# A change to a kernel

A Trainium2 kernel in Tile for eight cores. Each change is traced through the code before it is run; then its result is given, and at the end why.

## The inputs

From the reference program:

~~~python
D_MODEL = 2048
BATCH = 1
SEQ = 256
DEPTH = 2
N_MIXERS = 2
N_SSM_LAYERS = (DEPTH + 1) // 2
N_ATTN_LAYERS = DEPTH // 2
SSM_EXPAND = 2
D_INNER = SSM_EXPAND * D_MODEL
SSM_HEAD_DIM = 64
SSM_HEADS = D_INNER // SSM_HEAD_DIM
SSM_GROUPS = 8
SSM_STATE = 128
CONV_WIDTH = 4
CHUNK = 128
CONV_DIM = D_INNER + 2 * SSM_GROUPS * SSM_STATE
IN_PROJ_DIM = D_INNER + CONV_DIM + SSM_HEADS
ATTN_GROUPS = ((128, 1), (512, 4), (2048, 16))
N_ATTN_GROUPS = len(ATTN_GROUPS)
HEADS_PER_GROUP = 16
ATTN_HEAD_DIM = 64
ATTN_WIDTH = HEADS_PER_GROUP * ATTN_HEAD_DIM
QKV_DIM = 3 * N_ATTN_GROUPS * ATTN_WIDTH
D_FF = 4 * D_MODEL
EPS = 1e-5
kernel_name = "hybrid_ssd_dilated_alibi_trunk"
_drawn_inputs = setup_float32
def setup_float32(seed: int = 0) -> dict:
    key = jax.random.key(0)
    ks = jax.random.split(key, 20)
    f32 = jnp.float32
    nS, nA, L = N_SSM_LAYERS, N_ATTN_LAYERS, DEPTH
    def normal(k, shape, scale):
        return jax.random.normal(k, shape, f32) * scale
    x = jax.random.normal(ks[0], (BATCH, SEQ, D_MODEL), f32)
    norm_mix = 1.0 + normal(ks[1], (L, D_MODEL), 0.02)
    norm_mlp = 1.0 + normal(ks[2], (L, D_MODEL), 0.02)
    ssm_w_in = normal(ks[3], (nS, D_MODEL, IN_PROJ_DIM), D_MODEL ** -0.5)
    ssm_conv_w = normal(ks[4], (nS, CONV_WIDTH, CONV_DIM), CONV_WIDTH ** -0.5)
    ssm_conv_b = normal(ks[5], (nS, CONV_DIM), 0.02)
    dt0 = jnp.exp(jax.random.uniform(ks[6], (nS, SSM_HEADS), f32,
                                     math.log(1e-3), math.log(1e-1)))
    ssm_dt_bias = dt0 + jnp.log(-jnp.expm1(-dt0))
    ssm_a_log = jnp.log(jax.random.uniform(ks[7], (nS, SSM_HEADS), f32, 1.0, 16.0))
    ssm_d = 1.0 + normal(ks[8], (nS, SSM_HEADS), 0.02)
    ssm_norm_w = 1.0 + normal(ks[9], (nS, D_INNER), 0.02)
    ssm_w_out = normal(ks[10], (nS, D_INNER, D_MODEL), D_INNER ** -0.5)
    attn_w_qkv = normal(ks[11], (nA, D_MODEL, QKV_DIM), D_MODEL ** -0.5)
    attn_w_o = normal(ks[12], (nA, ATTN_WIDTH, D_MODEL), ATTN_WIDTH ** -0.5)
    mlp_w1 = normal(ks[13], (L, D_MODEL, D_FF), D_MODEL ** -0.5)
    mlp_w2 = normal(ks[14], (L, D_FF, D_MODEL), D_FF ** -0.5)
    final_norm = 1.0 + normal(ks[15], (D_MODEL,), 0.02)
    return {"x": x, "norm_mix": norm_mix, "norm_mlp": norm_mlp,
            "ssm_w_in": ssm_w_in, "ssm_conv_w": ssm_conv_w, "ssm_conv_b": ssm_conv_b,
            "ssm_dt_bias": ssm_dt_bias, "ssm_a_log": ssm_a_log, "ssm_d": ssm_d,
            "ssm_norm_w": ssm_norm_w, "ssm_w_out": ssm_w_out,
            "attn_w_qkv": attn_w_qkv, "attn_w_o": attn_w_o,
            "mlp_w1": mlp_w1, "mlp_w2": mlp_w2, "final_norm": final_norm}
def setup_float32(seed=0):
    import zlib
    import numpy as np
    out = dict(_drawn_inputs(seed))
    spreads = {}
    factors = {'norm_mlp': 2.763, 'ssm_d': 5.63, 'ssm_norm_w': 3.545, 'final_norm': 2.749}
    for name, (base, spread) in spreads.items():
        noise = np.random.default_rng([zlib.crc32(name.encode()), seed]).standard_normal(out[name].shape)
        drawn = base * np.exp(spread * noise) if base else spread * noise
        out[name] = __import__('jax').numpy.asarray(drawn.astype(out[name].dtype))
    for name, factor in factors.items():
        out[name] = (out[name] * factor).astype(out[name].dtype)
    return out
def setup_inputs():
    return {k: jnp.asarray(v).astype(jnp.bfloat16) for k, v in setup_float32(0).items()}
~~~

## The kernel

This version passes the check below. Parts that the changes do not touch are left out, as marked.

~~~python
import numpy as np
import ml_dtypes
from concourse import mybir, bass
from concourse.replica_groups import get_hbm_peer
BF = mybir.dt.bfloat16
F32 = mybir.dt.float32
I32 = mybir.dt.int32
ACT = mybir.ActivationFunctionType
ALU = mybir.AluOpType
AX = mybir.AxisListType
CORES = ("core_a", "core_b", "hbm")
EPS = 1e-5
NEG = -1e30
DEPTH = 3
def input_shard_spec():
    return {
        "ssm_w_out": (None, CORES, None),
        "attn_w_o": (None, CORES, None),
        "mlp_w1": (None, None, CORES),
        "mlp_w2": (None, CORES, None),
    }
def _consts():
    expand = np.zeros((8, 512))
    for c in range(512):
        expand[c // 64, c] = 1
    n = 48
    sl = np.exp2(-8.0 * np.arange(1, n + 1) / n).reshape(3, 16)
    slopes = np.stack([np.concatenate([sl[:, 2 * c], sl[:, 2 * c + 1]]) for c in range(8)])
    b = lambda a: np.ascontiguousarray(a.astype(ml_dtypes.bfloat16))
    return b(expand), np.ascontiguousarray(slopes.astype(np.float32))
def kernel(tc, ins, outs):
    nc = tc.nc
    PS = bass.MemoryType.PSUM
# ... lines 34 to 37 left out
    with ExitStack() as es:
        P = es.enter_context(tc.tile_pool(name="p", bufs=1))
        W = es.enter_context(tc.tile_pool(name="w", bufs=1))
        T = es.enter_context(tc.tile_pool(name="t", bufs=2))
        ACC = es.enter_context(tc.tile_pool(name="acc", bufs=6, space=PS))
        SM = es.enter_context(tc.tile_pool(name="sm", bufs=2, space=PS))
        es.enter_context(nc.allow_low_precision("bf16 kernel"))
        ET = mybir.EngineType
        es.enter_context(tc.manual_schedule(engines={ET.PE, ET.Activation, ET.DVE, ET.SP}))
        def acc(shape, dt=F32, nm="acc"):
            return ACC.tile(shape, dt, name=nm, tag="acc")
        def sm(shape, dt=F32, nm="sm"):
            return SM.tile(shape, dt, name=nm, tag="sm")
        xf = []
        for h in range(2):
            t = W.tile([128, 2048], BF, name=f"xf{h}", tag=f"w2_3_{h}")
            xf.append(t)
        aq = nc.scalar
        dist = P.tile([128, 256], I32, name="dist")
        nc.gpsimd.iota(dist[:], [[-1, 256]], base=128, channel_multiplier=1)
        rows = lambda ap: ap.rearrange("(m p) -> m p", p=128)
        vn = P.tile([128, 128], BF, name="vn")
        vec = P.tile([128, 128], BF, name="vec")
        vec0 = P.tile([128, 128], BF, name="vec0")
# ... lines 62 to 64 left out
        epst = P.tile([128, 1], F32, name="epst")
        nc.vector.memset(epst[:], EPS)
        cm = P.tile([128, 528], BF, name="cm")
# ... lines 68 to 71 left out
        ident, uincl, lstrict, meanm, sel = (cm[:, 0:128], cm[:, 128:256], cm[:, 256:384], cm[:, 384:512], cm[:, 512:528])
        d128 = dist[:, 0:128]
        nc.vector.memset(meanm, 1.0 / 2048)
        nc.vector.tensor_scalar(ident, d128, 128.0, None, op0=ALU.is_equal)
# ... lines 76 to 78 left out
        warm = P.tile([128, 1], F32, name="warm")
        nc.scalar.activation(warm[:], epst[:], ACT.Abs_reciprocal_sqrt)
        expd = P.tile([8, 512], BF, name="expd")
        hv = P.tile([128, 16], BF, name="hv")
# ... lines 83 to 92 left out
        dsk = P.tile([8, 1], BF, name="dsk")
        nc.gpsimd.dma_start(out=dsk[:], in_=ins["ssm_d"][0, bass.ds(pidg * 8, 8)].rearrange("(p o) -> p o", o=1))
        win = ins["ssm_w_in"]
        chain = []
        gate = []
        def wload(out, in_, depth=DEPTH):
            d = nc.sync.dma_start(out=out, in_=in_)
            while gate:
                tc.add_manual_dep(d.ins, gate.pop().ins.name,
                                  mybir.DependencyInfo(mybir.DependencyClass.Sync, mybir.DependencyReason.DATA), reason="after exchange")
            if len(chain) >= depth:
                tc.add_manual_dep(d.ins, chain[-depth].ins.name,
                                  mybir.DependencyInfo(mybir.DependencyClass.Sync, mybir.DependencyReason.DATA), reason="queue depth")
            chain.append(d)
        def wtile(tag, shape):
            return W.tile(shape, BF, name=tag, tag=tag)
        def kview(ap):
            return ap.rearrange("(k p) c -> p k c", p=128)
        nc.sync.dma_start(out=xf[1][:], in_=ins["x"][0, 128:256, :])
        wx = []
        for q in range(4):
            t = wtile(f"s{q}", [128, 4, 512])
            wload(out=t[:], in_=kview(win[0, q * 512:(q + 1) * 512, bass.ds(pid * 512 + 4096, 512)]))
            wx.append(t)
        wdt = wtile("wdt", [128, 16, 8])
        wload(out=wdt[:], in_=kview(win[0, :, bass.ds(pid * 8 + 10240, 8)]))
        wbc = []
        par = pid % 2
        for b in range(2):
            t = wtile(f"bc{b}", [128, 8, 256])
            wload(out=t[:], in_=kview(win[0, b * 1024:(b + 1) * 1024, bass.ds(pid * 128 + par * 896 + 8192, 256)]))
            wbc.append(t)
        xo = W.tile([32, 2048], BF, name="xo", tag="w2_2_1")
        nc.sync.dma_start(out=xo[:], in_=ins["x"][0].rearrange("(h t) f -> h t f", h=2)[:, bass.ds(pid * 16, 16), :])
        wz = []
        for q in range(4):
            t = wtile(f"s{4 + q}", [128, 4, 512])
            wload(out=t[:], in_=kview(win[0, q * 512:(q + 1) * 512, bass.ds(pid * 512, 512)]))
            wz.append(t)
        wout = []
        for n in range(4):
            t = wtile(f"wo{n}", [128, 4, 512])
            wload(out=t[:], in_=kview(ins["ssm_w_out"][0, :, n * 512:(n + 1) * 512]))
            wout.append(t)
        def wpart(t, src, n):
            m = t[:].shape[1] // n
            for i in range(n):
                wload(out=t[:, i * m:(i + 1) * m], in_=kview(src[i * m * 128:(i + 1) * m * 128]), depth=4)
                yield 1
        def load_mlp(l, w1, w2):
            for fh in range(2):
                for q in range(4):
                    t = w1[fh][q] = wtile(f"w1_{fh}_{q}", [128, 4, 512])
                    yield from wpart(t, ins["mlp_w1"][l, q * 512:(q + 1) * 512, fh * 512:(fh + 1) * 512], 2)
            for n in range(4):
                for q in range(2):
                    t = w2[n][q] = wtile(f"w2_{n}_{q}", [128, 4, 512])
                    yield from wpart(t, ins["mlp_w2"][l, q * 512:(q + 1) * 512, n * 512:(n + 1) * 512], 2)
        rsb = [P.tile([128, 2048], BF, name=f"rsb{h}") for h in range(2)]
        agb = [P.tile([128, 8, 256], BF, name=f"agb{h}") for h in range(2)]
        rbc = P.tile([128, 2, 2, 128], BF, name="rbc")
        snd = P.tile([128, 2, 2, 128], BF, name="snd")
# ... lines 155 to 157 left out
        def do_ag(h, src):
            s = sems.pop(0)
            inc = cc.remote_dma_broadcast_einops(agb[h][:], src[:], remote_sem=s, repeat="R p f -> S p R f")
            cc.wait_inc(s, inc, acquire=[agb[h][:]])
        def do_rsp(h, c0, c1, src):
            s = sems.pop(0)
            cs = slice(c0, c1)
            inc = cc.remote_dma_broadcast_einops(rsb[h][:, cs], src[:, cs], remote_sem=s, rearrange="R (S a) f -> S (R a) f")
            cc.wait_inc(s, inc, acquire=[rsb[h][:, cs]])
        def do_rs2(h, c, src):
            do_rsp(h, c * 1024, (c + 1) * 1024, src)
        def do_rs(h, src):
            s = sems.pop(0)
            inc = cc.remote_dma_broadcast_einops(rsb[h][:], src[:], remote_sem=s, rearrange="R (S a) f -> S (R a) f")
            cc.wait_inc(s, inc, acquire=[rsb[h][:]])
        def rsqrt(out, ms, scale):
            nc.scalar.activation(out, ms, ACT.Abs_reciprocal_sqrt, scale=scale, bias=epst[:])
        dgx = []
        def xin(h):
            jk = T.tile([128, 2048], BF, name="jk", tag="y4", bufs=2)
            ss = T.tile([128, 4], F32, name="ss")
            for c in range(2):
                ca, cb = c * 1024, c * 1024 + 512
                nc.scalar.activation(jk[:, ca:ca + 512], xf[h][:, ca:ca + 512], ACT.Square, accum_out=ss[:, 2 * c:2 * c + 1])
                nc.vector.scalar_tensor_tensor(jk[:, cb:cb + 512], xf[h][:, cb:cb + 512], 1.0, xf[h][:, cb:cb + 512],
                                               op0=ALU.mult, op1=ALU.mult, accum_out=ss[:, 2 * c + 1:2 * c + 2])
            st = T.tile([128, 1], F32, name="st")
            nc.vector.tensor_reduce(st[:], ss[:], axis=AX.X, op=ALU.add)
            r0 = T.tile([128, 1], F32, name="r0")
            rsqrt(r0[:], st[:], 1.0 / 2048)
            d = T.tile([128, 128], BF, name="dgx")
            nc.vector.tensor_scalar(d[:], ident, r0[:], 2048.0, op0=ALU.mult, op1=ALU.mult)
            dgx.append((d, r0))
        def preload(func):
            nc.scalar.activation(warm[:], epst[:], func)
        def xtrans(h):
            pts = []
            for i in range(4):
                pt = acc([128, 4, 128], nm="pt")
                for k in range(4):
                    c = i * 4 + k
                    nc.tensor.matmul(pt[:, k], lhsT=xf[h][:, c * 128:(c + 1) * 128], rhs=ident, start=True, stop=True)
                pts.append(pt)
                if h == 0 and i == 1:
                    pv = sm([128, 32], F32, "pv")
                    nc.tensor.matmul(pv[:], lhsT=vn[0:32, :], rhs=cm[0:32, 0:32], start=True, stop=True)
                    nc.vector.tensor_copy(vt[:, 0:32], pv[:])
            for i, pt in enumerate(pts):
                dst = agb[h][:].rearrange("p a b -> p (a b)")[:, i * 512:(i + 1) * 512].rearrange("p (k t) -> p k t", k=4)
                if i % 2 == 0:
                    nc.vector.tensor_tensor(dst, pt[:], vt[:, i * 4:i * 4 + 4].unsqueeze(2).broadcast_to([128, 4, 128]), op=ALU.mult)
                else:
                    for k in range(4):
                        nc.scalar.activation(dst[:, k], pt[:, k], ACT.Copy, scale=vt[:, i * 4 + k:i * 4 + k + 1])
        rb = P.tile([128, 2, 128], F32, name="rb")
        def xr(h):
            prb = sm([128, 128], F32, "prb")
            nc.tensor.matmul(prb[:], lhsT=meanm, rhs=dgx[h][0][:], start=True, stop=True)
            nc.vector.tensor_copy(rb[:, h], prb[:])
        def rbb(h, n):
            return rb[:, h].unsqueeze(1).broadcast_to([128, n, 128])
        def warmup(n):
            pw_ = sm([128, 128], F32, "pwarm")
            for _ in range(n):
                nc.tensor.matmul(pw_[:], lhsT=vec0[:], rhs=vec0[:], start=True, stop=True)
        vt = P.tile([128, 128], F32, name="vt")
        warmup(26)
# ... lines 225 to 228 left out
        xT = P.tile([128, 2, 16, 16], F32, name="xT")
        def xown():
            px = acc([128, 16, 32], nm="px")
            for m in range(16):
                nc.tensor.matmul(px[:, m, :], lhsT=xo[:, m * 128:(m + 1) * 128], rhs=cm[0:32, 0:32], start=True, stop=True)
            for h in range(2):
                nc.vector.tensor_copy(xT[:, h], px[:, :, h * 16:(h + 1) * 16])
        NS = [None, None]
        LAST = [None, None]
        def norm1q(h, dve=False):
            sq = T.tile([128, 16, 16], BF, name="sq", tag=f"sq{h}", bufs=1)
            if dve:
                nc.vector.tensor_tensor(sq[:], xT[:, h], xT[:, h], op=ALU.mult)
            else:
                nc.scalar.activation(sq[:], xT[:, h], ACT.Square)
            NS[h] = [sq, None]
        def norm1g(h, g0):
            gx = T.tile([128, 16, 16], F32, name="gx", tag=f"gx{h}", bufs=1)
            nc.vector.tensor_tensor(gx[:], xT[:, h], vt[:, g0:g0 + 16].unsqueeze(2).broadcast_to([128, 16, 16]), op=ALU.mult)
            NS[h][1] = gx
        def norm1s(h):
            sq, _ = NS[h]
            sqs = T.tile([128, 16], BF, name="sqs", tag=f"sqs{h}", bufs=1)
            nc.vector.tensor_reduce(sqs[:], sq[:].rearrange("p m t -> p t m"), axis=AX.X, op=ALU.add)
            NS[h][0] = sqs
        def norm2(h):
            sqs, gx = NS[h]
            pst = sm([128, 16], F32, "pst")
            sqs = sqs if isinstance(sqs, list) else [sqs[:]]
            for i, q in enumerate(sqs):
                nc.tensor.matmul(pst[:], lhsT=meanm, rhs=q, start=i == 0, stop=i == len(sqs) - 1)
            r = T.tile([128, 16], F32, name="r", tag=f"r{h}")
            rsqrt(r[:], pst[:], 1.0)
            hm = T.tile([128, 256], BF, name="hm", tag=f"hm{h}", bufs=1)
            LAST[0] = nc.vector.tensor_tensor(hm[:].rearrange("p (m t) -> p m t", m=16), gx[:], r[:].unsqueeze(1).broadcast_to([128, 16, 16]), op=ALU.mult)
            return hm
        def hk0(h, k):
            return agb[h][:].rearrange("p a b -> p (a b)")[:, k * 128:(k + 1) * 128]
        def hk(h, k):
            return agb[h][:, :, k * 16:(k + 1) * 16]
        ngA = P.tile([128, 8], F32, name="ngA")
        dch = P.tile([128, 4], F32, name="dch")
        dgD = P.tile([128, 4, 128], BF, name="dgD")
        dgW = wtile("dgb", [128, 24, 128])
        def prep():
            nc.vector.tensor_scalar(uincl, d128, 128.0, None, op0=ALU.is_le)
            nc.vector.tensor_scalar(lstrict, d128, 128.0, None, op0=ALU.is_gt)
            sel_i = P.tile([128, 16], I32, name="seli")
            nc.vector.tensor_single_scalar(sel_i[:], dist[:, 0:16], 15, op=ALU.bitwise_and)
            nc.vector.tensor_scalar(sel, sel_i[:], 0.0, None, op0=ALU.is_equal)
            pv2 = sm([128, 34], F32, "pv2")
            nc.tensor.matmul(pv2[:], lhsT=vec[:], rhs=cm[:, 0:34], start=True, stop=True)
            nc.vector.tensor_copy(vt[:, 80:114], pv2[:])
            pv3 = sm([128, 80], F32, "pv3")
            nc.tensor.matmul(pv3[:], lhsT=vn[:], rhs=cm[:, 0:80], start=True, stop=True)
            nc.vector.tensor_copy(vt[:, 32:80], pv3[:, 32:80])
            nc.scalar.activation(ngA[:], hv[:, 8:16], ACT.Exp)
            nc.vector.tensor_scalar(ngA[:], ngA[:], -1.0, None, op0=ALU.mult)
            for m in (4, 5, 0, 1, 2, 3):
                for t in range(4):
                    c = 80 + 4 * t + m if m < 4 else 96 + 2 * t + m - 4
                    (nc.vector if m > 3 else nc.gpsimd).tensor_scalar(dgW[:, t * 6 + m], ident, vt[:, c:c + 1], None, op0=ALU.mult)
        def prep2():
            pd = sm([128, 4], F32, "pd")
            for m in range(4):
                nc.tensor.matmul(pd[:, m:m + 1], lhsT=expd[:, m * 128:(m + 1) * 128], rhs=dsk[:], start=True, stop=True)
            nc.vector.tensor_copy(dch[:], pd[:])
            for m in range(4):
                nc.gpsimd.tensor_scalar(dgD[:, m], ident, dch[:, m:m + 1], None, op0=ALU.mult)
        uT = P.tile([128, 6, 260], BF, name="uT")
        nc.vector.memset(uT[:, :, 0:4], 0.0)
        state = P.tile([128, 512], BF, name="state")
        def b3(ap, n, m):
            return ap.unsqueeze(2).broadcast_to([128, n, m])
        R = [{}, {}]
        def dt2(h):
            r = R[h]
            pdt = sm([128, 8], F32, "pdt")
            for k in range(16):
                nc.tensor.matmul(pdt[:], lhsT=hk0(h, k), rhs=wdt[:, k, :], start=k == 0, stop=k == 15)
            d0 = T.tile([128, 8], F32, name="d0")
            nc.vector.scalar_tensor_tensor(d0[:], pdt[:], dgx[h][1][:], hv[:, 0:8], op0=ALU.mult, op1=ALU.add)
            dt = r["dt"] = T.tile([128, 8], F32, name="dt")
            nc.scalar.activation(dt[:], d0[:], ACT.Softplus)
            a = T.tile([128, 8], F32, name="a")
            nc.vector.tensor_tensor(a[:], dt[:], ngA[:], op=ALU.mult)
            ah = r["ah"] = T.tile([128, 8], BF, name="ah")
            nc.vector.tensor_copy(ah[:], a[:])
            al = r["al"] = T.tile([128, 8], BF, name="al")
            nc.vector.tensor_tensor(al[:], a[:], ah[:], op=ALU.subtract)
        def dt3(h):
            r = R[h]
            ah, al = r["ah"], r["al"]
            pc = sm([128, 16], F32, "pc")
            nc.tensor.matmul(pc[:, 0:8], lhsT=uincl, rhs=ah[:], start=True, stop=False, skip_group_check=True)
            nc.tensor.matmul(pc[:, 0:8], lhsT=uincl, rhs=al[:], start=False, stop=True, skip_group_check=True)
            nc.tensor.matmul(pc[:, 8:16], lhsT=lstrict, rhs=ah[:], start=False, stop=False, skip_group_check=True)
            nc.tensor.matmul(pc[:, 8:16], lhsT=lstrict, rhs=al[:], start=False, stop=True, skip_group_check=True)
            ec = r["ec"] = T.tile([128, 16], F32, name="ec")
            nc.scalar.activation(ec[:], pc[:], ACT.Exp)
            aU = r["aU"] = T.tile([128, 2, 8, 128], BF, name="aU", tag="y4", bufs=2)
            ub = uincl.unsqueeze(1).broadcast_to([128, 8, 128])
            nc.vector.tensor_tensor(aU[:, 0], ub, b3(ah[:], 8, 128), op=ALU.mult)
            nc.vector.tensor_tensor(aU[:, 1], ub, b3(al[:], 8, 128), op=ALU.mult)
        def dt4(h):
            r = R[h]
            LT = r["LT"] = T.tile([128, 8, 128], BF, name="LT", tag="b2", bufs=5)
            for g in range(2):
                pl = acc([128, 4, 128], nm="pl")
                for v in range(2):
                    nc.tensor.matmul(pl[:], lhsT=lstrict, rhs=r["aU"][:, v, g * 4:(g + 1) * 4, :], start=v == 0, stop=v == 1)
                nc.scalar.activation(LT[:, g * 4:(g + 1) * 4], pl[:], ACT.Exp)
        def s1x(h):
            o = 4 + h * 128
            pxx = acc([128, 4, 128], nm="pxx")
            for k in range(16):
                for m in range(4):
                    nc.tensor.matmul(pxx[:, m], lhsT=wx[k // 4][:, k % 4, m * 128:(m + 1) * 128], rhs=hk0(h, k),
                                     start=(k == 0 and m == 0), stop=k == 15, skip_group_check=True)
                    yield 1
            nc.vector.tensor_tensor(uT[:, 0:4, o:o + 128], pxx[:], rbb(h, 4), op=ALU.mult)
        def s1bc(h):
            o = 4 + h * 128
            pbc = acc([128, 2, 128], nm="pbc")
            for k in range(16):
                for b in range(2):
                    nc.tensor.matmul(pbc[:, b], lhsT=wbc[k // 8][:, k % 8, b * 128:(b + 1) * 128], rhs=hk0(h, k),
                                     start=(k == 0 and b == 0), stop=k == 15, skip_group_check=True)
                    yield 1
            nc.scalar.activation(snd[:, :, h, :], pbc[:], ACT.Copy)
# ... lines 359 to 372 left out
        def s1z(h):
            r = R[h]
            zs = r["zs"] = T.tile([128, 4, 128], BF, name="zs", tag="b1", bufs=6)
            n = 2 if h else 4
            for m0 in range(0, 4, n):
                pz = acc([128, n, 128], nm="pz")
                for k in range(16):
                    for m in range(n):
                        c = (m0 + m) * 128
                        nc.tensor.matmul(pz[:, m], lhsT=wz[k // 4][:, k % 4, c:c + 128], rhs=hk0(h, k),
                                         start=(k == 0 and m == 0), stop=k == 15, skip_group_check=True)
                        yield 1
                zr = T.tile([128, n, 128], F32, name="zr", tag="f3", bufs=2)
                nc.vector.tensor_tensor(zr[:], pz[:], rbb(h, n), op=ALU.mult)
                nc.scalar.activation(zs[:, m0:m0 + n], zr[:], ACT.Silu)
        def conv(h):
            o = 4 + h * 128
            xs = R[h]["xs"] = T.tile([128, 6, 128], BF, name="xs")
            for g, ms in enumerate(((4, 5), (0, 1, 2, 3))):
                pcv = acc([128, 4, 128], nm="pcv")
                for i, m in enumerate(ms):
                    for t in range(4):
                        nc.tensor.matmul(pcv[:, i], lhsT=dgW[:, t * 6 + m, :], rhs=uT[:, m, o - 3 + t:o + 125 + t],
                                         start=t == 0, stop=t == 3)
                for i, m in enumerate(ms):
                    nc.scalar.activation(xs[:, m], pcv[:, i], ACT.Silu, bias=vt[:, 104 + m:105 + m])
        def ssd1(h):
            r = R[h]
            xs, dt, LT = r["xs"], r["dt"], r["LT"]
            pcb = sm([128, 128], F32, "pcb")
            nc.tensor.matmul(pcb[:], lhsT=xs[:, 4], rhs=xs[:, 5], start=True, stop=True)
            cbm = T.tile([128, 128], BF, name="cbm")
            nc.vector.tensor_tensor(cbm[:], pcb[:], uincl, op=ALU.mult)
            M = r["M"] = T.tile([128, 8, 128], BF, name="M", tag="b2", bufs=5)
            nc.vector.tensor_tensor(M[:], LT[:], cbm[:].unsqueeze(1).broadcast_to([128, 8, 128]), op=ALU.mult)
            pxt = sm([128, 5, 128], BF, "pxt")
            for m in range(4):
                nc.tensor.transpose(pxt[:, m], xs[:, m], ident)
            if h == 0:
                nc.tensor.transpose(pxt[:, 4], xs[:, 4], ident)
                btk = r["btk"] = T.tile([128, 128], BF, name="btk", tag="b1", bufs=6)
                nc.scalar.copy(btk[:], pxt[:, 4])
            xdt = r["xdt"] = T.tile([128, 512], BF, name="xdt", tag="b1", bufs=6)
            nc.vector.tensor_tensor(xdt[:].rearrange("p (j d) -> p j d", j=8), pxt[:, 0:4].rearrange("p m (j d) -> p (m j) d", d=64),
                                    b3(dt[:], 8, 64), op=ALU.mult)
        def ssd2(h):
            r = R[h]
            xs, ec, M, xdt = r["xs"], r["ec"], r["M"], r["xdt"]
            py = acc([128, 512], nm="py")
            for m in range(4):
                nc.tensor.matmul(py[:, m * 128:(m + 1) * 128], lhsT=xs[:, m], rhs=dgD[:, m, :], start=m == 0, stop=False, skip_group_check=True)
            for j in range(8):
                nc.tensor.matmul(py[:, j * 64:(j + 1) * 64], lhsT=M[:, j, :], rhs=xdt[:, j * 64:(j + 1) * 64], start=False, stop=True, skip_group_check=True)
            ygb = r["ygb"] = T.tile([128, 512], BF, name="ygb", tag="b1", bufs=6)
            if h == 0:
                nc.vector.tensor_copy(ygb[:], py[:])
            else:
                po = acc([128, 512], nm="poff")
                nc.tensor.matmul(po[:], lhsT=xs[:, 5], rhs=state[:], start=True, stop=True)
                t1 = T.tile([128, 512], F32, name="t1", tag="f3", bufs=2)
                nc.vector.tensor_tensor(t1[:].rearrange("p (j d) -> p j d", j=8), po[:].rearrange("p (j d) -> p j d", j=8),
                                        b3(ec[:, 0:8], 8, 64), op=ALU.mult)
                nc.vector.tensor_tensor(ygb[:], t1[:], py[:], op=ALU.add)
        def ssd_state1(h):
            r = R[h]
            xdd = r["xdd"] = T.tile([128, 512], BF, name="xdd", tag="b1", bufs=6)
            nc.vector.tensor_tensor(xdd[:].rearrange("p (j d) -> p j d", j=8), r["xdt"][:].rearrange("p (j d) -> p j d", j=8),
                                    b3(r["ec"][:, 8:16], 8, 64), op=ALU.mult)
        def ssd_state2(h):
            r = R[h]
            pst = acc([128, 512], nm="pstt")
            nc.tensor.matmul(pst[:], lhsT=r["btk"][:], rhs=r["xdd"][:], start=True, stop=True)
            nc.scalar.copy(state[:], pst[:])
        def ssd3(h):
            for _ in ssd3_gen(h):
                pass
        def ssd3_gen(h):
            r = R[h]
            pyt = sm([128, 4, 128], BF, "pyt")
            for m in range(4):
                nc.tensor.transpose(pyt[:, m], r["ygb"][:, m * 128:(m + 1) * 128], ident)
            yT = r["yT"] = T.tile([128, 4, 128], BF, name="yT", tag="b1", bufs=6)
            yg = T.tile([128, 4, 128], F32, name="yg", tag="f3", bufs=2)
            ysq = r["ysq"] = T.tile([128, 4, 128], BF, name="ysq", tag="b1", bufs=6)
            def sqpart(ms):
                nc.vector.tensor_tensor(yg[:, ms], pyt[:, ms], r["zs"][:, ms], op=ALU.mult)
                nc.scalar.activation(ysq[:, ms], yg[:, ms], ACT.Square)
            for m0 in (0, 2):
                for m in (m0, m0 + 1):
                    nc.vector.scalar_tensor_tensor(yT[:, m], pyt[:, m], vt[:, 110 + m:111 + m], r["zs"][:, m], op0=ALU.mult, op1=ALU.mult)
                if h and m0 == 0:
                    sqpart(slice(0, 2))
                yield
            sqpart(slice(2 * h, 4))
        def ystat(h):
            r = R[h]
            pss = sm([128, 1], F32, "pss")
            for m in range(4):
                nc.tensor.matmul(pss[:], lhsT=r["ysq"][:, m], rhs=meanm[:, 0:1], start=m == 0, stop=m == 3)
            ry = r["ry"] = T.tile([128, 1], F32, name="ry")
            rsqrt(ry[:], pss[:], 4.0)
            if h == 0:
                preload(ACT.Silu)
        def lastblock(lhs, rhs, nk, dst, scale=None, cuts=(0, 256, 512)):
            for c in range(len(cuts) - 1):
                cs = slice(cuts[c], cuts[c + 1])
                n = cuts[c + 1] - cuts[c]
                pw = acc([128, n], nm="pw")
                for k in range(nk):
                    nc.tensor.matmul(pw[:], lhsT=lhs(k), rhs=rhs(k, cs), start=k == 0, stop=k == nk - 1)
                    yield n // 128
                evac(c, dst[:, cs], pw[:], scale() if scale else None)
        def evac(n, dst, src, scale=None):
            if n % 2:
                if scale is None:
                    i = nc.vector.tensor_copy(dst, src)
                else:
                    i = nc.vector.tensor_scalar(dst, src, scale, None, op0=ALU.mult)
            else:
                if scale is None:
                    i = nc.scalar.copy(dst, src)
                else:
                    i = nc.scalar.activation(dst, src, ACT.Copy, scale=scale)
            LAST[n % 2] = i
        def outp(h):
            r = R[h]
            ys = T.tile([128, 2048], BF, name="ys", tag="y4", bufs=2)
            pws = []
            nk = 2 if h else 4
            for k0 in range(0, 4, nk):
                for n in range(3):
# ... lines 504 to 512 left out
                    if n == 1 + h:
                        for i in range(2):
                            evac(i, ys[:, i * 512:(i + 1) * 512], pws[i][:], r["ry"][:])
                        do_rs2(h, 0, ys)
                    if n == 2:
                        evac(n, ys[:, n * 512:(n + 1) * 512], pws[n][:], r["ry"][:])
            yield from lastblock(lambda k: r["yT"][:, k], lambda k, cs: wout[3][:, k, cs], 4, ys[:, 1536:2048], lambda: r["ry"][:])
            do_rs2(h, 1, ys)
        def fold(h):
            pf = acc([128, 16, 16], nm="pf")
            for m in range(16):
                nc.tensor.matmul(pf[:, m], lhsT=rsb[h][:, m * 128:(m + 1) * 128], rhs=sel, start=True, stop=True)
            nc.vector.tensor_tensor(xT[:, h], xT[:, h], pf[:], op=ALU.add)
        def step1(h, g0):
            fold(h)
            norm1q(h)
            norm1g(h, g0)
            norm1s(h)
        def step1f(h, c):
            ms = slice(c * 8, (c + 1) * 8)
            pf = acc([128, 8, 16], nm="pf")
            for i in range(8):
                m = c * 8 + i
                nc.tensor.matmul(pf[:, i], lhsT=rsb[h][:, m * 128:(m + 1) * 128], rhs=sel, start=True, stop=True)
            if c == 0:
                sq = T.tile([128, 16, 16], BF, name="sq", tag=f"sq{h}", bufs=1)
                NS[h] = [[sq[:, m] for m in range(16)], sq]
            sq = NS[h][1]
            nc.vector.tensor_tensor(xT[:, h, ms], xT[:, h, ms], pf[:], op=ALU.add)
            nc.scalar.activation(sq[:, ms], xT[:, h, ms], ACT.Square)
        def step2(h):
            do_ag(h, norm2(h))
        def mlp1(h, w1):
            aT = R[h]["aT"] = T.tile([128, 8, 128], BF, name="aT", tag="b2", bufs=5)
            for fh in range(2):
                pa = acc([128, 4, 128], nm="pa")
                for k in range(16):
                    for f in range(4):
                        nc.tensor.matmul(pa[:, f], lhsT=w1[fh][k // 4][:, k % 4, f * 128:(f + 1) * 128], rhs=hk(h, k),
                                         start=(k == 0 and f == 0), stop=k == 15, skip_group_check=True)
                        yield 1
                rl = T.tile([128, 4, 128], F32, name="rl", tag="f3", bufs=2)
                nc.scalar.activation(rl[:], pa[:], ACT.Relu)
                nc.vector.tensor_tensor(aT[:, fh * 4:(fh + 1) * 4], rl[:], rl[:], op=ALU.mult)
        def mlp2(h, w2, last=False):
            aT = R[h]["aT"]
            ys = T.tile([128, 2048], BF, name="ys", tag="y4", bufs=2)
# ... lines 560 to 564 left out
            for n in range(2):
                evac(n, ys[:, n * 512:(n + 1) * 512], pws[n][:])
            if last:
                do_rsp(h, 0, 1024, ys)
            pw = acc([128, 512], nm="pw")
            for f in range(8):
                nc.tensor.matmul(pw[:], lhsT=aT[:, f], rhs=w2[2][f // 4][:, f % 4, :], start=f == 0, stop=f == 7)
                yield 4
            evac(2, ys[:, 1024:1536], pw[:])
            lhs, rhs = lambda f: aT[:, f], lambda f, cs: w2[3][f // 4][:, f % 4, cs]
            if last:
# ... lines 576 to 584 left out
        kT = P.tile([128, 3, 256], BF, name="kT")
        vk = P.tile([128, 2, 3, 128], BF, name="vk")
        qp = [[P.tile([128, 3, 128], BF, name=f"qp{h}{e}") for e in range(2)] for h in range(2)]
        for h in range(2):
            nc.gpsimd.memset(qp[h][0][64:128], 0.0)
            nc.gpsimd.memset(qp[h][1][0:64], 0.0)
        w1a, w2a, w1b, w2b = ([[None] * 4 for _ in range(n)] for n in (2, 4, 2, 4))
        def prep_bias():
            ca = LD["ca"] = T.tile([128, 4, 256], BF, name="ca", tag="b2", bufs=5)
            tb = T.tile([128, 2, 256], I32, name="tb", tag="f3", bufs=2)
# ... lines 595 to 597 left out
            nc.vector.tensor_scalar(ca[:, 1], dist[:], 128.0, NEG, op0=ALU.is_gt, op1=ALU.mult)
            nc.vector.tensor_tensor(ca[:, 1], ca[:, 1], tf, op=ALU.add)
            for g, dil in ((1, 4), (2, 16)):
                nc.vector.tensor_single_scalar(tb[:, 0], dist[:], dil - 1, op=ALU.bitwise_and)
                nc.vector.tensor_scalar(ca[:, 1 + g], tb[:, 0], 0.0, NEG, op0=ALU.not_equal, op1=ALU.mult)
                nc.vector.tensor_tensor(ca[:, 1 + g], ca[:, 1 + g], tf, op=ALU.add)
            for e in range(2):
                for g in range(3):
                    nc.vector.scalar_tensor_tensor(LD["bias"][:, e, g], LD["ca"][:, 0], slp[:, e * 3 + g:e * 3 + g + 1], LD["ca"][:, 1 + g], op0=ALU.mult, op1=ALU.add)
        AS = [{}, {}]
        def qkv_qk(h):
# ... lines 609 to 623 left out
        def qkv_v(h):
            pv_ = acc([128, 3, 128], nm="pvv")
            for g in range(3):
                for k in range(16):
                    nc.tensor.matmul(pv_[:, g], lhsT=wq[6 + g][:, k, :], rhs=hk(h, k), start=k == 0, stop=k == 15)
                    yield 1
            vT = AS[h]["vT"] = T.tile([128, 3, 128], BF, name="vT", tag="b2", bufs=5)
            nc.vector.tensor_copy(vT[:], pv_[:])
        def vtrans(h):
            pvt = sm([128, 3, 128], BF, "pvt")
            for g in range(3):
                nc.tensor.transpose(pvt[:, g], AS[h]["vT"][:, g], ident)
            nc.scalar.copy(vk[:, h], pvt[:])
        def score(h, e):
            for _ in score_gen(h, e):
                pass
        def score_gen(h, e):
            nk = 128 * (h + 1)
            sb = T.tile([128, 3, nk], F32, name="sb", tag="f3", bufs=2)
            mx = T.tile([128, 3], F32, name="mx")
            pscs = []
            ptile = [acc([128, 2, nk], nm="psc"), acc([128, 1, nk], nm="psc")]
            for g in range(3):
                psc = ptile[g // 2][:, g % 2]
                nc.tensor.matmul(psc, lhsT=qp[h][e][:, g], rhs=kT[:, g, 0:nk], start=True, stop=True)
                pscs.append(psc)
            for g in range(3):
                nc.vector.tensor_tensor_reduce(sb[:, g], pscs[g], LD["bias"][:, e, g, 256 - nk:256], scale=1.0, scalar=3.0 * NEG,
                                               op0=ALU.add, op1=ALU.max, accum_out=mx[:, g:g + 1])
                yield
            nm = T.tile([128, 1], F32, name="nm")
            nc.vector.tensor_reduce(nm[:], mx[:], axis=AX.X, op=ALU.max, negate=True)
            yield
            pe = T.tile([128, 3, nk], BF, name="pe", tag="b2", bufs=5)
            den = T.tile([128, 1], F32, name="den")
            nc.scalar.activation(pe[:], sb[:], ACT.Exp, bias=nm[:], accum_out=den[:])
            AS[h][e] = pe, den
        def ptrans(h, e):
            pe, rd = AS[h][e]
            nb = 3 * (h + 1)
            ppt = acc([128, nb, 128], BF, nm="ppt")
            pef = pe[:].rearrange("p g k -> p (g k)")
            for b in range(nb):
                nc.tensor.transpose(ppt[:, b], pef[:, b * 128:(b + 1) * 128], ident)
            pT = T.tile([128, nb, 128], BF, name="pT", tag="b2", bufs=5)
            evac(e, pT[:], ppt[:])
            AS[h][e] = pT, rd
        def pval(h):
            nb = 3 * (h + 1)
            osb = AS[h]["o"] = T.tile([128, 128], BF, name="osb")
            for e in range(2):
                pT, den = AS[h][e]
                rd = T.tile([128, 1], F32, name="rd")
                nc.vector.reciprocal(rd[:], den[:])
                pov = sm([128, 64], F32, "pov")
                for b in range(nb):
                    g, kb = divmod(b, h + 1)
                    nc.tensor.matmul(pov[:], lhsT=pT[:, b], rhs=vk[:, kb, g, e * 64:(e + 1) * 64],
                                     start=b == 0, stop=b == nb - 1)
                nc.vector.tensor_scalar(osb[:, e * 64:(e + 1) * 64], pov[:], rd[:], None, op0=ALU.mult)
        def otrans(h):
            pot = sm([128, 128], BF, "pot")
            nc.tensor.transpose(pot[:], AS[h]["o"][:], ident)
            oT = AS[h]["oT"] = T.tile([128, 128], BF, name="oT")
            nc.vector.tensor_copy(oT[:], pot[:])
        def wop(h):
            ys = T.tile([128, 2048], BF, name="ys", tag="y4", bufs=2)
            for n in range(3):
                pw = acc([128, 512], nm="pw")
                nc.tensor.matmul(pw[:], lhsT=AS[h]["oT"][:], rhs=LD["wo"][:, n, :], start=True, stop=True)
                evac(n, ys[:, n * 512:(n + 1) * 512], pw[:])
                if n == 1 and h == 0:
                    do_rs2(h, 0, ys)
            for _ in lastblock(lambda k: AS[h]["oT"][:], lambda k, cs: LD["wo"][:, 3, cs], 1, ys[:, 1536:2048]):
                pass
            if h == 0:
                do_rs2(h, 1, ys)
            else:
                do_rs(h, ys)
        FN = [{}, {}]
        Z = {}
        def fin_prep():
            Z["t"] = wtile("dgb", [128, 24 * 128])
            Z["v"] = Z["t"][:, 0:8 * 257].rearrange("p (g c) -> p g c", c=257)[:, :, 0:256].rearrange("p g (i t e) -> p g i t e", i=2, e=8)[:, :, :, :, 0]
            nc.gpsimd.memset(Z["t"][:, 0:2048], 0.0)
            Z["sel"] = T.tile([128, 16], F32, name="fsel", bufs=1)
            nc.vector.tensor_reduce(Z["sel"][:], ident.rearrange("p (t g) -> p t g", g=8), axis=AX.X, op=ALU.add)
        def fin_fold(h, m0, m1):
            f = FN[h]
            if m0 == 0:
                f["sq"] = T.tile([128, 16, 16], BF, name="sq", tag=f"sq{h}", bufs=1)
                f["pst"] = sm([128, 16], F32, "pst")
                f["pft"] = [acc([128, 128], nm="pft") for _ in range(2)]
            n = m1 - m0
            pf = acc([128, n, 16], nm="pf")
            for i in range(n):
                m = m0 + i
                nc.tensor.matmul(pf[:, i], lhsT=rsb[h][:, m * 128:(m + 1) * 128], rhs=sel, start=True, stop=True)
            xs = xT[:, h, m0:m1]
            nc.vector.tensor_tensor(xs, xs, pf[:], op=ALU.add)
            nc.scalar.activation(f["sq"][:, m0:m1], xs, ACT.Square)
            g2 = lambda ap: ap.rearrange("p (g i) t -> p g i t", i=2)
            nc.vector.tensor_tensor(Z["v"][:, m0 // 2:m1 // 2], g2(xs),
                                    g2(vt[:, 64 + m0:64 + m1].unsqueeze(2).broadcast_to([128, n, 16])), op=ALU.mult)
        def fin_stat(h, m0, m1):
            f = FN[h]
            for m in range(m0, m1):
                nc.tensor.matmul(f["pst"][:], lhsT=meanm, rhs=f["sq"][:, m], start=m == 0, stop=m == 15)
            if m1 == 16:
                v = T.tile([128, 16], F32, name="fv")
                rsqrt(v[:], f["pst"][:], 1.0)
                fs = T.tile([128, 17], F32, name="fs")
                nc.vector.scalar_tensor_tensor(fs[:, 0:16], v[:], 1.0, Z["sel"][:], op0=ALU.mult, op1=ALU.mult, accum_out=fs[:, 16:17])
                f["r"] = fs[:, 16:17]
        def fin_trans(h, m0, m1):
            f = FN[h]
            for m in range(m0, m1):
                nc.tensor.matmul(f["pft"][m % 2][:], lhsT=Z["t"][:, m * 128:(m + 1) * 128], rhs=ident, start=m < 2, stop=m >= 14)
        def fin_out(h):
            f = FN[h]
            ft = T.tile([128, 256], BF, name="ft", tag=f"hm{h}", bufs=1)
            for i in range(2):
                evac(i, ft[:, i * 128:(i + 1) * 128], f["pft"][i][:], f["r"])
            ov = outs[0][0, h * 128:(h + 1) * 128].rearrange("(R t) (g c) -> R (t g) c", t=16, c=256).rearrange("R p c -> p R c")
            n = 2 + 2 * h
            for j in range(n):
                ps = slice(j * (128 // n), (j + 1) * (128 // n))
                s = sems.pop(0)
                inc = cc.remote_dma_broadcast_einops(agb[h][ps], ft[ps], remote_sem=s, repeat="R p f -> S p R f")
                cc.wait_inc(s, inc, acquire=[agb[h][ps]])
                (nc.scalar if h and j % 2 else nc.sync).dma_start(out=ov[ps], in_=agb[h][ps])
        wq = []
        slp = P.tile([128, 6], F32, name="slp")
        LD = {}
        def load_attn():
            nc.sync.dma_start(out=slp[:], in_=d_slope[bass.ds(pid, 1), :].broadcast_to([128, 6]))
            LD["bias"] = W.tile([128, 2, 3, 256], F32, name="bias", tag="dgb")
            qd = ins["attn_w_qkv"]
            QT = [f"s{i}" for i in range(8)] + ["wq8"]
            for b in range(9):
                t = wtile(QT[b], [128, 16, 128])
                wq.append(t)
                yield from wpart(t, qd[0, :, bass.ds(pid * 128 + b * 1024, 128)], 4)
            LD["wo"] = wtile("wo0", [128, 4, 512])
            for i in range(2):
                wload(out=LD["wo"][:, 2 * i:2 * i + 2], in_=ins["attn_w_o"][0].rearrange("p (n c) -> p n c", n=4)[:, 2 * i:2 * i + 2], depth=4)
                yield 1
        def gl(g, n=None):
            gate.extend([i for i in LAST if i is not None])
            run(g, n)
        def run(g, n=None):
            c = 0
            for u in g:
                c += u or 0
                if n is not None and c >= n:
                    return
        def chain_gens(*gs):
            for g in gs:
                yield from g
        xa, bca, za = s1x(0), s1bc(0), s1z(0)
        xb, bcb, zb = s1x(1), s1bc(1), s1z(1)
        for _ in range(2):
            run(xa, 16)
            run(xb, 16)
        xr(0)
        run(xa, 16)
        run(xb, 16)
        prep()
# ... lines 792 to 835 left out
        fold(0)
        norm1q(0, True)
        preload(ACT.Abs_reciprocal_sqrt)
        norm1s(0)
# ... lines 840 to 876 left out
        run(lb, 8)
        run(va, 8)
        score(0, 0)
        score(0, 1)
        run(va)
        ptrans(0, 0)
        run(qb, 4)
        ptrans(0, 1)
        run(qb, 4)
        vtrans(0)
        run(qb, 11)
        pval(0)
        run(qb, 13)
        otrans(0)
        run(qb, 5)
        wop(0)
        gl(lb, 5)
        run(qb, 43)
        preload(ACT.Abs_reciprocal_sqrt)
        step1f(0, 0)
        run(qb, 8)
        step1f(0, 1)
        norm1g(0, 48)
        run(qb)
        run(vb, 7)
        step2(0)
        preload(ACT.Exp)
        gl(lb, 16)
        run(vb, 9)
        score(1, 0)
        run(vb, 12)
        score(1, 1)
        run(vb)
        ma, mb = chain_gens(mlp1(0, w1b), mlp2(0, w2b, True)), chain_gens(mlp1(1, w1b), mlp2(1, w2b, True))
        run(ma, 20)
        vtrans(1)
        ptrans(1, 0)
        run(ma, 12)
        ptrans(1, 1)
        run(ma, 12)
        pval(1)
        run(ma, 13)
        otrans(1)
        run(ma, 8)
        wop(1)
        fin_prep()
        gl(lb)
        run(ma, 63)
        step1(1, 48)
        run(ma, 46)
        step2(1)
        run(ma)
        run(mb, 50)
        fin_fold(0, 0, 16)
        run(mb, 20)
        fin_trans(0, 0, 16)
        fin_stat(0, 0, 16)
        fin_out(0)
        run(mb)
        fin_fold(1, 0, 8)
        fin_stat(1, 0, 8)
        fin_trans(1, 0, 8)
        fin_fold(1, 8, 14)
        fin_fold(1, 14, 16)
        fin_stat(1, 8, 14)
        fin_stat(1, 14, 16)
        fin_trans(1, 8, 16)
        fin_out(1)
~~~

## The check

Each version is built for the chip and then run in the instruction-level simulator with its race detector on. The run must end, and the outputs must be finite and agree with the reference within bounds. A version can fail by a data race, a semaphore race, a deadlock, NaN or inf, wrong values, a read of memory that it has not written, or a refusal by the build. The simulator fills memory that was never written with NaN and refuses most reads of bytes that still belong to an earlier tile. Tile gives a tile its slot at its first write; tiles of one tag take their slots in the order in which the code first writes them, while other ready work may be reordered; a deadlock over slots is found when the kernel is built.

## Change 1, to the kernel above

~~~diff
--- before.py
+++ after.py
@@ -702,17 +702,12 @@
                 do_rs(h, ys)
         FN = [{}, {}]
         Z = {}
-        def fin_prep():
-            Z["t"] = wtile("dgb", [128, 24 * 128])
-            Z["v"] = Z["t"][:, 0:8 * 257].rearrange("p (g c) -> p g c", c=257)[:, :, 0:256].rearrange("p g (i t e) -> p g i t e", i=2, e=8)[:, :, :, :, 0]
-            nc.gpsimd.memset(Z["t"][:, 0:2048], 0.0)
-            Z["sel"] = T.tile([128, 16], F32, name="fsel", bufs=1)
-            nc.vector.tensor_reduce(Z["sel"][:], ident.rearrange("p (t g) -> p t g", g=8), axis=AX.X, op=ALU.add)
+        ZT = [P.tile([128, 2, 16, 8], BF, name="zt")] * 2
         def fin_fold(h, m0, m1):
             f = FN[h]
             if m0 == 0:
-                f["sq"] = T.tile([128, 16, 16], BF, name="sq", tag=f"sq{h}", bufs=1)
-                f["pst"] = sm([128, 16], F32, "pst")
+                f["sq"] = wtile("dgb", [128, 24, 128])
+                f["pst"] = sm([128, 1], F32, "pst")
                 f["pft"] = [acc([128, 128], nm="pft") for _ in range(2)]
             n = m1 - m0
             pf = acc([128, n, 16], nm="pf")
@@ -721,29 +716,26 @@
                 nc.tensor.matmul(pf[:, i], lhsT=rsb[h][:, m * 128:(m + 1) * 128], rhs=sel, start=True, stop=True)
             xs = xT[:, h, m0:m1]
             nc.vector.tensor_tensor(xs, xs, pf[:], op=ALU.add)
-            nc.scalar.activation(f["sq"][:, m0:m1], xs, ACT.Square)
+            nc.scalar.activation(f["sq"][:, m0:m1].rearrange("p m (t g) -> p m t g", g=8), xs.unsqueeze(3).broadcast_to([128, n, 16, 8]), ACT.Square)
             g2 = lambda ap: ap.rearrange("p (g i) t -> p g i t", i=2)
-            nc.vector.tensor_tensor(Z["v"][:, m0 // 2:m1 // 2], g2(xs),
+            nc.vector.tensor_tensor(ZT[h][:].rearrange("p i t g -> p g i t")[:, m0 // 2:m1 // 2], g2(xs),
                                     g2(vt[:, 64 + m0:64 + m1].unsqueeze(2).broadcast_to([128, n, 16])), op=ALU.mult)
         def fin_stat(h, m0, m1):
             f = FN[h]
             for m in range(m0, m1):
-                nc.tensor.matmul(f["pst"][:], lhsT=meanm, rhs=f["sq"][:, m], start=m == 0, stop=m == 15)
+                nc.tensor.matmul(f["pst"][:], lhsT=f["sq"][:, m], rhs=meanm[:, 0:1], start=m == 0, stop=m == 15)
             if m1 == 16:
-                v = T.tile([128, 16], F32, name="fv")
-                rsqrt(v[:], f["pst"][:], 1.0)
-                fs = T.tile([128, 17], F32, name="fs")
-                nc.vector.scalar_tensor_tensor(fs[:, 0:16], v[:], 1.0, Z["sel"][:], op0=ALU.mult, op1=ALU.mult, accum_out=fs[:, 16:17])
-                f["r"] = fs[:, 16:17]
-        def fin_trans(h, m0, m1):
+                f["r"] = T.tile([128, 1], F32, name="fs")
+                rsqrt(f["r"][:], f["pst"][:], 1.0)
+        def fin_trans(h):
             f = FN[h]
-            for m in range(m0, m1):
-                nc.tensor.matmul(f["pft"][m % 2][:], lhsT=Z["t"][:, m * 128:(m + 1) * 128], rhs=ident, start=m < 2, stop=m >= 14)
+            for i in range(2):
+                nc.tensor.matmul(f["pft"][i][:], lhsT=ZT[h][:, i].rearrange("p t g -> p (t g)"), rhs=ident, start=True, stop=True)
         def fin_out(h):
             f = FN[h]
             ft = T.tile([128, 256], BF, name="ft", tag=f"hm{h}", bufs=1)
             for i in range(2):
-                evac(i, ft[:, i * 128:(i + 1) * 128], f["pft"][i][:], f["r"])
+                evac(i, ft[:, i * 128:(i + 1) * 128], f["pft"][i][:], f["r"][:])
             ov = outs[0][0, h * 128:(h + 1) * 128].rearrange("(R t) (g c) -> R (t g) c", t=16, c=256).rearrange("R p c -> p R c")
             n = 2 + 2 * h
             for j in range(n):
@@ -919,7 +911,6 @@
         otrans(1)
         run(ma, 8)
         wop(1)
-        fin_prep()
         gl(lb)
         run(ma, 63)
         step1(1, 48)
@@ -929,16 +920,15 @@
         run(mb, 50)
         fin_fold(0, 0, 16)
         run(mb, 20)
-        fin_trans(0, 0, 16)
+        fin_trans(0)
         fin_stat(0, 0, 16)
         fin_out(0)
         run(mb)
         fin_fold(1, 0, 8)
         fin_stat(1, 0, 8)
-        fin_trans(1, 0, 8)
         fin_fold(1, 8, 14)
+        fin_stat(1, 8, 14)
         fin_fold(1, 14, 16)
-        fin_stat(1, 8, 14)
+        fin_trans(1)
         fin_stat(1, 14, 16)
-        fin_trans(1, 8, 16)
         fin_out(1)
~~~

### Trace

**Step 1. The diff, hunk by hunk.**
- `fin_prep` goes: the "dgb" tile `Z["t"]` [128, 3072] BF, its gpsimd memset, `Z["sel"]`. In its place `ZT = [P.tile([128, 2, 16, 8], BF, name="zt")] * 2`: one tile in pool P (bufs=1), named twice.
- `fin_fold`: `f["sq"]` becomes `wtile("dgb", [128, 24, 128])`, per h; `f["pst"]` becomes [128, 1] in tag "sm" (2 slots).
- Square writes a broadcast [128, n, 16, 8]; the gain product writes `ZT[h]` through a permuted view.
- `fin_stat`: operands swapped; `f["r"]` is [128, 1] from `rsqrt`.
- `fin_trans(h)`: two matmuls, each `start=True, stop=True`.
- `fin_out`: scale is `f["r"][:]`.
- Call sites: `fin_prep()` gone; `fin_trans(1)` placed once, after `fin_fold(1, 14, 16)`.

**Step 2. Does the new arithmetic give the same result?**
Old layout: `Z["t"]` column for group g, i, t, e=0 is g·257 + i·128 + t·8. For block m = 2g+i this is m·128 + g + t·8. So block m held column t·8+g, and the matmul against `ident` summed over g into `pft[i]` row t·8+g. New: `ZT[h][:, i]` flattened "(t g)" puts xs[2g+i, t] at t·8+g. `lhsT.T @ ident` gives output row t·8+g, column p, the same. The lhsT is contiguous, 128 columns of BF.
The view `"p i t g -> p g i t"` sliced `[:, m0//2:m1//2]` has shape [128, n/2, 2, 16]; `g2(xs)` has the same shape. For m0=8, m1=14: g 4..7, n/2 = 3. For 14..16: g=7. All three operands agree at four dimensions.

**Step 3. The statistic.**
`f["sq"][:, m]` is [128, 128] with column t·8+g = xs²[p, m, t], copied over g. `lhsT=f["sq"][:, m]`, `rhs=meanm[:, 0:1]` (1/2048, bf16) gives out[t·8+g, 0] = Σ_p x²/2048. Summed over m 0..15, it is the mean over 2048 features of token t, on the partition that `pft` uses. `rsqrt(..., 1.0)` adds EPS and yields [128, 1]. The old `Z["sel"]` selected v[:, p//8] for partition p: the same number. Bf16 squares were used before as well. The values agree.

**Step 4. Shapes and engine rules of the Square.**
`f["sq"][:, m0:m1]` on a [128, 24, 128] tile: m 0..16 of 24, then "(t g)" split with g=8: [128, n, 16, 8]. The input is `xs` [128, n, 16] with a stride-0 last dim. As patterns: partition plus three free dims, at most four dims in total. For n=16 it reads 2048 elements per partition in SBUF, on ScalarE. The repeated name is in a source, not in a destination. Legal operands. The PSUM tile `pst` [128,1] takes M=128, N=1, as `ystat` does with `meanm[:, 0:1]`.

**Step 5. Tag "dgb": who held that slot, and can both h tiles have it?**
W has bufs=1, so the tag has one slot. Writers in order: `dgW` (written in `prep`, read by `conv`), `LD["bias"]` (written in `prep_bias`, last read in `score(1, 1)`), then `FN[0]["sq"]`, then `FN[1]["sq"]`. Sizes: `dgW` 24·128·2 = 6144 B; bias 2·3·256·4 = 6144 B; new 6144 B. The slot does not grow.
FN[0] sq is first written in `fin_fold(0, 0, 16)`, after `score(1, 1)` in program order. Its last reader is `fin_stat(0, 0, 16)`. FN[1] sq is first written in `fin_fold(1, 0, 8)`, called after `fin_out(0)`. So sq 0's release needs only the PE matmuls of `fin_stat(0,…)`, issued earlier on PE than anything of `fin_fold(1,…)`. There is no cycle: the ScalarE Square waits for PE, and those PE matmuls wait only on earlier work, such as the Square of h=0.
Between these calls `run(mb)` issues PE work that does not depend on the new tile.

**Step 6. Are unwritten parts read?**
sq has 24 rows; only 0..15 are written and `fin_stat` reads m 0..15. For h=1: fold 0..8, stat 0..8; fold 8..14, stat 8..14; fold 14..16, `fin_trans(1)`, stat 14..16. Each stat follows its fold. ZT: for h=0 the one fold writes all g 0..7, both i, all t, e.g. 2·16·8 = 256 elements. For h=1 g 0..3, 4..6, 7 are all written before `fin_trans(1)`. The removed memset cleared the zero gaps; no gaps remain to be read.

**Step 7. One `ZT` tile for both halves: a race?**
`[...] * 2` gives the same object, so `ZT[0]` and `ZT[1]` are the same bytes. `fin_fold(1, 0, 8)` overwrites what `fin_trans(0)` reads. `fin_trans(0)` is issued earlier, on PE; the DVE write comes later in the code. Both accesses are on one tile, and Tile tracks WAR from a tile's access history, so the DVE write waits for the two PE reads. `fin_trans(0)` needs only DVE's h=0 product. No cycle, and the data used is h=0's. The old `Z["t"]` was shared in the same way, but the closure is the tracking of this very tile.

**Step 8. PSUM slots.**
Tag "acc" has 6 banks, "sm" 2: eight in all. `fin_fold(0)` calls `acc` for two `pft`, then one `pf`; slots are given at first write. `pft` is first written in `fin_trans(0)`, after `run(mb, 20)`. In h=1 it was written in `fin_trans(1, 0, 8)`; now it is first written after `pf` of `fin_fold(1, 14, 16)`.
The question is whether "tiles of one tag are first written in the order in which the code writes them" is met: pf(0..8), pf(8..14), pf(14..16), pft, pft is simply the write order. Each pf is released after its DVE add. Five tiles, six slots, and earlier ones free themselves.
In h=0: mlp2 tiles alive in `run(mb)` are partly left out, but the pft order against them is as it was: `fin_trans(0)` sits in the same place with the same tiles, released by `fin_out(0)`'s evacs.

**Step 9. "sm" and the pending accumulation.**
`pst` for h=0 is first written in `fin_stat(0)`, one group m=0..15, in its own bank. For h=1 the group spans three calls; `fin_trans(1)` falls in between, into `pft` banks, two further banks. `start=True` there clears only their own bank's bits, as the Trainium skill's PSUM page describes for a zero region. Fold matmuls go to `pf` banks. So `pst` accumulates undisturbed. No other `sm` call lies between.
Both `pft[i]` are now one-shot matmuls of `start=True, stop=True`; nothing else accumulates there.

**Step 10. Queue order on manually scheduled engines.**
PE, Activation, DVE and SP follow code order. PE in h=1: fold pf(14..16), transposes, stat 14..16. The transposes wait on DVE's product of 14..16; stat waits on ACT's Square of 14..16. DVE: add, product; ACT: Square after add. Then `fin_out`: evac 0 on ACT, after `rsqrt` in ACT order, which waits on stat; evac 1 on DVE reads `f["r"]` from ACT. All waits point backward.
For h=0 `fin_trans(0)` precedes `fin_stat(0)`; the same holds. `evac`'s scale is now a [128, 1] F32 tile AP, legal for ACT and as a DVE pointer scalar; the `f["r"][:]` name exists because m1 == 16 has run.

**Step 11. Tags in T and the removed gpsimd wait.**
"fs" becomes [128, 1] with two buffers; "fv" and "fsel" go; the tag `sq{h}` loses its last user but keeps `norm1q`/`step1f`. h=0's rsqrt writes one "fs", h=1's the other. The removed memset had waited for `LD["bias"]`'s release; now the Square waits for it, on ACT, after `score(1,1)`'s DVE reads, which come earlier.
Space: P gains 512 B; T loses "fv" 128 B, "fsel" 64 B and most of "fs". Growth is small.

**Step 12. Does a name or a call stay behind?**
`Z = {}` stays, unused. In the printed lines `Z["t"]`, `Z["v"]` and `Z["sel"]` have no user left. All printed `fin_trans` calls take one argument. Lines left out sit before the final sections and would not call these.

**Step 13. Weighing.**
No fault was found. The riskiest access is `ZT[1]` being the same tile as `ZT[0]`, closed by the tracked WAR of `fin_fold(1, 0, 8)` against `fin_trans(0)`, issued before it. Next is the reused "dgb" slot, closed by `fin_stat(0, 0, 16)` preceding the second tile's first write. The forecast is that the version passes.

Verdict before the run: it passes the check (chance of passing: 88 in 100).

### Result

The version passed the check.

## Why change 1 passed

A near version was refused by the build:

~~~text
AssertionError: matmul: the stationary operand (lhsT) lowers to [[256, 128], [1, 16], [0, 8]], which must be a [K, M] pattern with exactly one free dimension (got 3 dims including the partition dim); slice or rearrange lhsT so its free dims merge (the compiler back end: "RHS AP can only have one free dimension")
~~~

From that version to this one:

~~~diff
--- before.py
+++ after.py
@@ -703,9 +703,9 @@
         FN = [{}, {}]
         Z = {}
-        ZT = [P.tile([128, 2, 16, 8], BF, name=f"zt{h}") for h in range(2)]
+        ZT = [P.tile([128, 2, 16, 8], BF, name="zt")] * 2
         def fin_fold(h, m0, m1):
             f = FN[h]
             if m0 == 0:
-                f["sq"] = T.tile([128, 16, 16], BF, name="sq", tag=f"sq{h}", bufs=1)
+                f["sq"] = wtile("dgb", [128, 24, 128])
                 f["pst"] = sm([128, 1], F32, "pst")
                 f["pft"] = [acc([128, 128], nm="pft") for _ in range(2)]
@@ -717,5 +717,5 @@
             xs = xT[:, h, m0:m1]
             nc.vector.tensor_tensor(xs, xs, pf[:], op=ALU.add)
-            nc.scalar.activation(f["sq"][:, m0:m1], xs, ACT.Square)
+            nc.scalar.activation(f["sq"][:, m0:m1].rearrange("p m (t g) -> p m t g", g=8), xs.unsqueeze(3).broadcast_to([128, n, 16, 8]), ACT.Square)
             g2 = lambda ap: ap.rearrange("p (g i) t -> p g i t", i=2)
             nc.vector.tensor_tensor(ZT[h][:].rearrange("p i t g -> p g i t")[:, m0 // 2:m1 // 2], g2(xs),
@@ -724,5 +724,5 @@
             f = FN[h]
             for m in range(m0, m1):
-                nc.tensor.matmul(f["pst"][:], lhsT=f["sq"][:, m].unsqueeze(2).broadcast_to([128, 16, 8]), rhs=meanm[:, 0:1], start=m == 0, stop=m == 15)
+                nc.tensor.matmul(f["pst"][:], lhsT=f["sq"][:, m], rhs=meanm[:, 0:1], start=m == 0, stop=m == 15)
             if m1 == 16:
                 f["r"] = T.tile([128, 1], F32, name="fs")
~~~

The likeliest place to break was the stationary operand of the statistic matmul. With the squares as `lhsT`, to get the mean on the partition `t*8+g` that `pft` uses, each token's square must appear eight times along M. The near version did this inside the operand: `f["sq"][:, m].unsqueeze(2).broadcast_to([128, 16, 8])` on a [128, 16, 16] tile. That lowers to `[[256, 128], [1, 16], [0, 8]]`: a stride of 1 over 16 and a stride of 0 over 8 cannot merge into one dimension, so the build refused it.

The rule comes from the message, not from a skill page: outside DoubleRow, `lhsT` as lowered, with the free dimensions that can merge merged, must have exactly one free dimension besides the partition. In this version the ACT Square does the repetition, its stride-0 dimension being on the source, `xs.unsqueeze(3).broadcast_to([128, n, 16, 8])`. It writes rows 0 to 15 of a [128, 24, 128] tile, so `lhsT=f["sq"][:, m]` is 128 contiguous columns. `ZT[h][:, i]` flattens to one dimension too.

Two other changes hold. The one slot of "dgb" passes from `LD["bias"]`, last read in `score(1, 1)`, to the h=0 squares and, after `fin_stat(0, 0, 16)`, to the h=1 squares. The shared `ZT` tile is rewritten only after `fin_trans(0)` has read it, by Tile's dependency tracking.

The trace in hindsight. Step 3 decided it: it reads `f["sq"][:, m]` as [128, 128] with column t·8+g, which makes the operand one run of 128. Yet no step asked whether a stationary operand may have two free dimensions, and step 13 named the shared `ZT` as the riskiest access instead. Step 12 ("Lines left out sit before the final sections and would not call these") and step 8's `mlp2` tiles rested on left-out lines. The pass settles, in build and simulator, the "dgb" hand-over of step 5 and the `ZT` reuse of step 7. A chip run is not run.

To carry over. When a change feeds a repeated or permuted view to a matmul as `lhsT`, write out its lowered pattern and check that the free dimensions merge into one. In `lhsT`, a stride-0 repeat that cannot merge is refused; it can instead be written into the tile by an earlier instruction, as the ACT Square does here.
